# A change to a kernel

A Trainium2 kernel in Tile. Each change is traced through the code before it is run; then its result is given, and at the end why.

## The inputs

From the reference program:

~~~python
D_MODEL = 2048
BATCH = 1
SEQ = 1024
DEPTH = 1
ATT_HEAD_DIM = D_MODEL // 16
ATT_HEADS = 8
ATT_KV_HEADS = 2
ATT_WIDTH = ATT_HEADS * ATT_HEAD_DIM
ATT_KV_WIDTH = ATT_KV_HEADS * ATT_HEAD_DIM
WINDOW = 128
ATT_BLOCK = 128
ROPE_THETA = 10000.0
M_HEADS = 4
M_V_DIM = D_MODEL // 8
M_QK_DIM = M_V_DIM // 2
M_WIDTH = M_HEADS * M_V_DIM
M_QK_WIDTH = M_HEADS * M_QK_DIM
M_CHUNK = 64
MIX_WIDTH = ATT_WIDTH + M_WIDTH
IN_SIZES = (ATT_WIDTH, ATT_KV_WIDTH, ATT_KV_WIDTH, M_QK_WIDTH, M_QK_WIDTH, M_WIDTH, M_WIDTH, 4 * M_HEADS)
IN_WIDTH = ATT_WIDTH + 2 * ATT_KV_WIDTH + 2 * M_QK_WIDTH + 2 * M_WIDTH + 4 * M_HEADS
N_EXPERTS = 16
EXPERT_FF = D_MODEL // 2
CAPACITY_FACTOR = 2
EPS = 1e-6
kernel_name = "hymba_style_swa_mlstm_ec_moe_encoder"
_drawn_inputs = setup_inputs
def setup_inputs(seed: int = 0) -> dict:
    key = jax.random.key(seed)
    ks = jax.random.split(key, 16)
    f32 = jnp.float32
    nrm = lambda k, shape, scale: jax.random.normal(k, shape, f32) * scale
    f_bias = jnp.linspace(3.0, 6.0, M_HEADS, dtype=f32)
    gate_noise = nrm(ks[5], (DEPTH, 4, M_HEADS), 0.1)
    b_gates = gate_noise + jnp.stack([jnp.zeros((M_HEADS,), f32), jnp.zeros((M_HEADS,), f32), f_bias, f_bias])[None]
    return {
        "x": nrm(ks[0], (BATCH, SEQ, D_MODEL), 1.0),
        "c": nrm(ks[1], (BATCH, D_MODEL), 1.0),
        "w_ada": nrm(ks[2], (DEPTH, D_MODEL, 6 * D_MODEL), 0.5 * D_MODEL ** -0.5),
        "b_ada": nrm(ks[3], (DEPTH, 6 * D_MODEL), 0.01),
        "w_in": nrm(ks[4], (DEPTH, D_MODEL, IN_WIDTH), D_MODEL ** -0.5),
        "b_gates": b_gates,
        "q_gain": 1.0 + nrm(ks[6], (DEPTH, ATT_HEAD_DIM), 0.1),
        "k_gain": 1.0 + nrm(ks[7], (DEPTH, ATT_HEAD_DIM), 0.1),
        "sink": nrm(ks[8], (DEPTH, ATT_HEADS), 1.0),
        "m_gain": 1.0 + nrm(ks[9], (DEPTH, M_WIDTH), 0.1),
        "w_out": nrm(ks[10], (DEPTH, MIX_WIDTH, D_MODEL), MIX_WIDTH ** -0.5),
        "w_router": nrm(ks[11], (DEPTH, D_MODEL, N_EXPERTS), D_MODEL ** -0.5),
        "w_gate": nrm(ks[12], (DEPTH, N_EXPERTS, D_MODEL, EXPERT_FF), D_MODEL ** -0.5),
        "w_up": nrm(ks[13], (DEPTH, N_EXPERTS, D_MODEL, EXPERT_FF), D_MODEL ** -0.5),
        "w_down": nrm(ks[14], (DEPTH, N_EXPERTS, EXPERT_FF, D_MODEL), EXPERT_FF ** -0.5),
    }
def setup_inputs(seed=0):
    import zlib
    import numpy as np
    out = dict(_drawn_inputs(seed))
    spreads = {}
    factors = {'b_ada': 5.603, 'q_gain': 8.0, 'k_gain': 8.0, 'sink': 8.0, 'm_gain': 4.556}
    for name, (base, spread) in spreads.items():
        noise = np.random.default_rng([zlib.crc32(name.encode()), seed]).standard_normal(out[name].shape)
        drawn = base * np.exp(spread * noise) if base else spread * noise
        out[name] = __import__('jax').numpy.asarray(drawn.astype(out[name].dtype))
    for name, factor in factors.items():
        out[name] = (out[name] * factor).astype(out[name].dtype)
    return out
~~~

## The kernel

This version passes the check below. Parts that the changes do not touch are left out, as marked.

~~~python
import math
from contextlib import ExitStack, nullcontext
import numpy as np
import concourse.bass as bass
import concourse.tile as tile
from concourse import mybir
from concourse._compat import with_exitstack
F32 = mybir.dt.float32
F32R = mybir.dt.float32r
BF = mybir.dt.bfloat16
I32 = mybir.dt.int32
AF = mybir.ActivationFunctionType
OP = mybir.AluOpType
AX = mybir.AxisListType
PSUM = bass.MemoryType.PSUM
D = 2048
S = 1024
DH = 128
KT = D // 128
NT = S // 128
IN_W = 4624
AQ, AK, AV, MQ, MK, MV, MO, MG = 0, 1024, 1280, 1536, 2048, 2560, 3584, 4608
EPS = 1e-6
QSCALE = DH ** -0.5
BIG = 1e30
RING = 14
FIRST = [(i if i < 6 else i + 2, i) for i in range(8)] + [(10, 14), (11, 8), (12, 9), (13, 10), (14, 11),
                                                         (6, 15), (7, 16), (15, 12), (16, 13)]
RB = 1
XTB = 2
XTL = 2
XRB = 2
GROUPS = ((0, 4), (4, 6), (6, 8))
XL = 2
XB = ["acc", "acc", "t", "acc"]
PACE, PACEQ = 1.75, 0.5
YB = 5
NLO = 3
PACES = 1
XTN = 7
AEB = 3
PLAIN = tuple((cc, half) for cc in range(4) for half in range(2))
MIXED = ((0, 0), (2, 0), (0, 1), (2, 1), (1, 0), (3, 0), (1, 1), (3, 1))
DIRECT = ((0, 2), (0, 3))
FIRST_Q = (0, 2, 1, 3)
def _dram(nc, name, shape, dt=F32):
    return nc.dram_tensor(name, shape, dt, kind="Internal").ap()
def view(ap, offset, dims):
    return bass.AP(tensor=ap.tensor, offset=ap.offset + offset, ap=dims)
class Filler:
    def __init__(self):
        self.queue = []
    def add(self, gen):
        self.queue.append(gen)
    def step(self, n=1):
        while n and self.queue:
            try:
                next(self.queue[0])
                n -= 1
            except StopIteration:
                self.queue.pop(0)
    def drain(self):
        while self.queue:
            self.step()
@with_exitstack
def tile_kernel(ctx: ExitStack, tc: tile.TileContext, x, c, w_ada, b_ada, w_in, b_gates, q_gain, k_gain, sink,
# ... lines 67 to 72 left out
    qT_d = _dram(nc, "qT_d", (8, 128, S))
    kT_d = _dram(nc, "kT_d", (2, 128, S))
    v_d = _dram(nc, "v_d", (2, 128, NT, DH))
    mqT_d = _dram(nc, "mqT_d", (4, 128, S))
# ... lines 77 to 89 left out
    consts = ctx.enter_context(tc.tile_pool(name="consts", bufs=1))
    big = ctx.enter_context(tc.tile_pool(name="big", bufs=1))
    mc_cm = tc.tile_pool(name="mixconsts", bufs=1)
    mc = mc_cm.__enter__()
    wp_cm = tc.tile_pool(name="wp", bufs=3)
    wp = wp_cm.__enter__()
    psA = ctx.enter_context(tc.tile_pool(name="psA", bufs=4, space=PSUM))
    psB = ctx.enter_context(tc.tile_pool(name="psB", bufs=2, space=PSUM))
    def rsqrt(dst, src, tmp):
        nc.scalar.activation(tmp, src, AF.Ln)
        nc.scalar.activation(dst, tmp, AF.Exp, scale=-0.5)
        nc.vector.tensor_mul(tmp, dst, dst)
        nc.vector.tensor_mul(tmp, tmp, src)
        nc.vector.tensor_scalar(tmp, tmp, -0.5, 1.5, op0=OP.mult, op1=OP.add)
        nc.vector.tensor_mul(dst, dst, tmp)
    def bank(tag="s", pool=None, dt=F32):
        pool = pool or (psA if tag == "acc" else psB)
        return pool.tile([128, 512], dt, name=tag, tag=tag)
    ident = consts.tile([128, 128], F32, name="ident")
    nc.scalar.dma_start(ident, ident_in)
    ones = consts.tile([128, 128], F32, name="ones")
    nc.vector.memset(ones, 1.0)
    consts.tile([128, 32], F32, name="pad")
    cols = mc.tile([128, 108], F32, name="cols")
    b_col = cols[:, 0:96]
    sc1p = [mc.tile([128, 4], F32, name=f"sc1p{u}") for u in range(4)]
    sh1 = mc.tile([128, 16], F32, name="sh1")
    csil = mc.tile([128, 16], F32, name="csil")
    qg = mc.tile([128, 2], F32, name="qg")
    kg = mc.tile([128, 2], F32, name="kg")
    mean = mc.tile([128, 2], F32, name="mean")
# ... lines 121 to 123 left out
    gb = mc.tile([128, 1], F32, name="gb")
    nc.vector.memset(gb, 0.0)
    maskA = mc.tile([128, 384], F32, name="maskA", tag="maskA")
    sinkb = mc.tile([128, 8], F32, name="sinkb")
    mc.tile([128, 40], F32, name="pad")
    craw = mc.tile([128, 16], F32, name="craw")
    nc.gpsimd.dma_start(craw, view(c, 0, [[16, 128], [1, 16]]))
    ce = mc.tile([128, 16], F32, name="ce")
# ... lines 132 to 135 left out
    rows = mc.tile([108, 128], F32, name="rows")
# ... lines 137 to 144 left out
    nc.vector.tensor_scalar(qg, cols[:, 96:98], QSCALE, None, op0=OP.mult)
    nc.vector.tensor_copy(kg, cols[:, 98:100])
    ada_fill, att_fill = Filler(), Filler()
    nc.scalar.preload_act_table_set("natural_log_exp_and_others")
    mx_cm = tc.tile_pool(name="mx", bufs=1)
    mx = mx_cm.__enter__()
    hp = tc.tile_pool(name="hp", bufs=1)
    hpool = hp.__enter__()
    def quad(slot, dt=F32R):
        pool = hpool if slot > 4 else big if slot in (1, 2, 3) else mx
        return pool.tile([128, 4, S], dt, name=f"quad{slot}", tag=f"quad{slot}")
# ... lines 156 to 160 left out
    def ada_unit(pool, u, rows_at_once, eng, alu):
        acc = pool.tile([128, 512], F32, name="ada_acc", bufs=2 if pool is ae else 1)
        for j0 in range(0, 16, rows_at_once):
            t = pool.tile([128, rows_at_once, 512], F32, name="ada_w")
            eng.dma_start(t, view(w_ada, j0 * 6 * D + u * 512,
                                  [[16 * 6 * D, 128], [6 * D, rows_at_once], [1, 512]]))
            for j in range(rows_at_once):
                k = j0 + j
                if k == 0:
                    alu.tensor_scalar(acc, t[:, j], csil[:, 0:1], None, op0=OP.mult)
                else:
                    alu.scalar_tensor_tensor(acc, t[:, j], csil[:, k:k + 1], acc, op0=OP.mult, op1=OP.add)
            yield None
        yield acc
    def ada_col(pool, u, dst, bcol, plus, rows_at_once, eng, ps=None, alu=nc.vector):
        acc = None
        for acc in ada_unit(pool, u, rows_at_once, eng, alu):
            if acc is None:
                yield
        ps = bank("t") if ps is None else ps
        for b in range(4):
            nc.tensor.matmul(ps[:, b:b + 1], acc[:, b * 128:(b + 1) * 128], ones[:, 0:1], start=True, stop=True)
        nc.vector.scalar_tensor_tensor(dst, ps[:, 0:4], plus, bcol, op0=OP.add, op1=OP.add)
        yield
    def ada_row(pool, u, rows_at_once, eng):
        col = pool.tile([128, 4], F32, name="ada_c", bufs=2)
        yield from ada_col(pool, u, col, b_col[:, 4 * u:4 * u + 4], 0.0, rows_at_once, eng)
        ps = bank("t")
        nc.tensor.transpose(ps[0:4, 0:128], col, ident)
        row = pool.tile([4, 128], F32, name="ada_r", bufs=2)
        nc.vector.tensor_copy(row, ps[0:4, 0:128])
        eng.dma_start(view(mod_d, (u - 8) * 512, [[128, 4], [1, 128]]), row)
        yield
    ae_cm = tc.tile_pool(name="adae", bufs=AEB, side="right")
    ae = ae_cm.__enter__()
    ps_scale = bank("s")
    with tc.tile_pool(name="xp", bufs=1, side="right") as xp:
        epsc = xp.tile([128, 1], F32, name="epsc")
        nc.vector.memset(epsc, EPS)
        def x_scale(i):
            xt = []
            for q in range(2):
                xt.append(xp.tile([128, 1024], F32, name="xt", tag="xt", bufs=XTN))
                nc.sync.dma_start(xt[q], x[i * 128:(i + 1) * 128, q * 1024:(q + 1) * 1024])
            dg = xp.tile([128, 128], F32, name="dg", tag="dg", bufs=3)
            ss = xp.tile([128, 5], F32, name="ss", tag="ss", bufs=4)
            for q in range(2):
                sq = wp.tile([128, 1024], BF, name="ev", tag="ev", bufs=2)
                nc.scalar.activation(sq, xt[q], AF.Square, accum_out=ss[:, q:q + 1])
            nc.vector.tensor_scalar(ss[:, 4:5], ss[:, 0:1], ss[:, 1:2], 1.0 / D, op0=OP.add, op1=OP.mult)
            nc.scalar.activation(ss[:, 2:3], ss[:, 4:5], AF.Ln, bias=epsc)
            nc.vector.tensor_scalar(ss[:, 1:2], ss[:, 4:5], EPS, None, op0=OP.add)
            nc.scalar.activation(ss[:, 2:3], ss[:, 2:3], AF.Exp, scale=-0.5)
            nc.vector.tensor_scalar(ss[:, 3:4], ss[:, 2:3], ss[:, 2:3], ss[:, 1:2], op0=OP.mult, op1=OP.mult)
            nc.vector.tensor_scalar(ss[:, 3:4], ss[:, 3:4], -0.5, 1.5, op0=OP.mult, op1=OP.add)
            nc.vector.tensor_scalar(dg, ident, ss[:, 2:3], ss[:, 3:4], op0=OP.mult, op1=OP.mult)
            return xt, dg
        ahead = [x_scale(i) for i in range(XL)]
        for i in range(NT):
            if i + XL < NT:
                ahead.append(x_scale(i + XL))
            xt, dg = ahead[i]
            for q in range(4):
                ps = bank(XB[(4 * i + q) % len(XB)])
                for j in range(4):
                    k = 4 * q + j
                    nc.tensor.matmul(ps[:, j * 128:(j + 1) * 128], xt[q // 2][:, k % 8 * 128:(k % 8 + 1) * 128], dg, start=True, stop=True)
                p3 = ps.rearrange("p (j n) -> p j n", j=4)
                dst = hh4[q][:, :, i * 128:(i + 1) * 128]
                last_copy = nc.scalar.copy(dst, p3)
                nc.vector.tensor_sub(hl4[q][:, :, i * 128:(i + 1) * 128], p3, dst)
    ap_cm = tc.tile_pool(name="adap", bufs=2)
    ap = ap_cm.__enter__()
    bp_cm = tc.tile_pool(name="bias", bufs=1)
    bp = bp_cm.__enter__()
    gcol = mc.tile([128, 3, 64], F32, name="gcol")
    alb = mc.tile([128, 64], F32, name="alb")
    def gate_prep(pool):
        F, B = slice(0, 32), slice(32, 64)
        def t64(name, n=128, bufs=1):
            return pool.tile([64, n], F32, name=name, tag=name, bufs=bufs)
        gi, gf = t64("gi"), t64("gf")
        for dst, q in ((gi, 0), (gf, 2)):
            nc.sync.dma_start(dst, view(gate_d, 4 * q * S, [[128, 64], [1, 128]]))
        cur = t64("gs", bufs=2)
        nc.vector.tensor_scalar(cur, gf, 0.0, None, op0=OP.min)
        nc.scalar.activation(gf, gf, AF.Abs)
        nc.scalar.activation(gf, gf, AF.Exp, scale=-1.0)
        nc.vector.tensor_scalar(gf, gf, 1.0, None, op0=OP.add)
        nc.scalar.activation(gf, gf, AF.Ln)
        nc.vector.tensor_sub(cur, cur, gf)
        yield
        def scan(cur, op):
            s = 1
            while s < 128:
                nxt = t64("gs", bufs=2)
                nc.vector.tensor_tensor(nxt[F, s:], cur[F, s:], cur[F, :128 - s], op)
                nc.vector.tensor_copy(nxt[F, :s], cur[F, :s])
                nc.vector.tensor_tensor(nxt[B, :128 - s], cur[B, :128 - s], cur[B, s:], op)
                nc.vector.tensor_copy(nxt[B, 128 - s:], cur[B, 128 - s:])
                cur, s = nxt, 2 * s
            return cur
        cur = scan(cur, OP.add)
        b = t64("gb")
        nc.vector.tensor_copy(b, cur)
        yield
        a = t64("ga")
        nc.vector.tensor_sub(a, gi, b)
        M = scan(a, OP.max)
        red = t64("gr", 2)
        nc.vector.tensor_copy(red[F, 0:1], b[F, 127:128])
        nc.vector.tensor_copy(red[F, 1:2], M[F, 127:128])
        nc.vector.tensor_copy(red[B, 0:1], b[B, 0:1])
        nc.vector.tensor_copy(red[B, 1:2], M[B, 0:1])
        nc.sync.dma_start(view(red_d, 0, [[1, 64], [64, 2]]), red)
        rt = t64("grt", 16).rearrange("p (a c) -> p a c", a=2)
        for d in range(2):
            nc.sync.dma_start(rt[32 * d:32 * d + 4], view(red_d, 32 * d, [[8, 4], [64, 2], [1, 8]]))
        yield
        mp = t64("gmp", 9)
        nc.vector.memset(mp, 0.0)
        for i in range(8):
            nc.vector.scalar_tensor_tensor(mp[0:4, i + 1:i + 2], mp[0:4, i:i + 1], rt[0:4, 1, i:i + 1],
                                           rt[0:4, 0, i:i + 1], op0=OP.max, op1=OP.add)
            j = 7 - i
            nc.vector.scalar_tensor_tensor(mp[32:36, j:j + 1], mp[32:36, j + 1:j + 2], rt[32:36, 1, j:j + 1],
                                           rt[32:36, 0, j:j + 1], op0=OP.max, op1=OP.add)
        nc.sync.dma_start(view(mp_d, 0, [[8, 4], [1, 8]]), mp[0:4, 0:8])
        nc.sync.dma_start(view(mp_d, 32, [[8, 4], [1, 8]]), mp[32:36, 1:9])
        mcol = t64("gmc", 4)
        nc.sync.dma_start(mcol[:, 0:1], mp_d)
        yield
        nc.vector.tensor_scalar(M, M, mcol[:, 0:1], None, op0=OP.max)
        nc.sync.dma_start(M_d, M)
        nc.vector.tensor_max(mcol[:, 1:2], mcol[:, 0:1], red[:, 1:2])
        nc.vector.tensor_scalar(mcol[:, 2:3], mcol[:, 1:2], -1.0, None, op0=OP.mult)
        nc.scalar.activation(mcol[:, 3:4], mcol[:, 0:1], AF.Exp, bias=mcol[:, 2:3])
        nc.sync.dma_start(al_d, mcol[:, 3:4])
        e = t64("gf")
        nc.scalar.activation(e, M, AF.Exp, bias=mcol[:, 0:1], scale=-1.0)
        nc.sync.dma_start(e_d, e)
        nc.vector.tensor_add(b, b, M)
        nc.scalar.activation(b, b, AF.Exp, scale=-1.0)
        es = t64("gi")
        nc.scalar.activation(es, a, AF.Exp, bias=mcol[:, 2:3])
        nc.sync.dma_start(alb, view(al_d, 0, [[0, 128], [1, 64]]))
        yield
        ps = bank("t")
        for i, t in enumerate((a, b, es)):
            nc.tensor.transpose(ps[:, i * 64:(i + 1) * 64], t, ident[0:64, 0:64])
        nc.vector.tensor_copy(gcol.rearrange("p a b -> p (a b)"), ps[:, 0:192])
        yield
    def paired(t, x, put):
        return t.rearrange("p (x h d) -> p x h d" if put else "p (h x d) -> p x h d", x=2, h=2)[:, x]
    def split(raw, kt, width, scale, perm=False):
        n = raw.shape[1]
        hi = wp.tile([128, n, width], F32R, name="w_hi", tag="w_hi")
        lo = wp.tile([128, n, width], F32R, name="w_lo", tag="w_lo")
        if scale is None:
            nc.scalar.copy(hi, raw)
            nc.vector.tensor_sub(lo, raw, hi)
            return hi, lo
        for j in range(n):
            k = kt + j
            s = scale[k // 4][:, k % 4:k % 4 + 1]
            r, h, l = raw[:, j, :width], hi[:, j], lo[:, j]
            parts = [(r, h, l)]
            if perm:
                parts = [(paired(r, x, False), paired(h, x, True), paired(l, x, True)) for x in range(2)]
            for r, h, l in parts:
                nc.scalar.mul(h, r, s)
                nc.vector.scalar_tensor_tensor(l, r, s, h, op0=OP.mult, op1=OP.subtract)
        return hi, lo
    def bias_step(accv, raw, kt):
        for j in range(raw.shape[1]):
            s = sh1[:, kt + j:kt + j + 1]
            if kt + j == 0:
                nc.vector.tensor_scalar(accv, raw[:, j], s, None, op0=OP.mult)
            else:
                nc.vector.scalar_tensor_tensor(accv, raw[:, j], s, accv, op0=OP.mult, op1=OP.add)
    def load_w(pool, col0, width, kt, n, name, bufs=None):
        raw = pool.tile([128, n, width], F32, name=name, tag=name, bufs=bufs)
        nc.sync.dma_start(raw, view(w_in, kt * 128 * IN_W + col0, [[IN_W, 128], [128 * IN_W, n], [1, width]]))
        return raw
    def bias_cols(accv, nsub, perm=False):
        if perm:
            acc0, accv = accv, bp.tile([128, 256], F32, name="accq", tag="accq", bufs=1)
            for x in range(2):
                nc.scalar.copy(paired(accv, x, True), paired(acc0, x, False))
        ps = bank("t")
        for sub in range(nsub):
            nc.tensor.matmul(ps[:, sub:sub + 1], accv[:, sub * 128:(sub + 1) * 128], ones[:, 0:1],
                             start=True, stop=True)
        col = mc.tile([128, 2], F32, name="bcol", tag="bcol", bufs=4)
        nc.scalar.copy(col[:, 0:nsub], ps[:, 0:nsub])
        return col
    def mm3(ps, ah, al, bh, bl, start, stop):
        nc.tensor.matmul(ps, ah, bh, start=start, stop=False)
        nc.tensor.matmul(ps, ah, bl, start=False, stop=False)
        return nc.tensor.matmul(ps, al, bh, start=False, stop=stop)
    def accv_tile(width):
        t = bp.tile([128, 512], F32, name="accv", tag="accv", bufs=2)
        return t[:, 0:width]
    def block_T(col0, evac, shifted=True, before=None, pace=PACE, perm=False):
        nsub = 2
        accs = [[bank("acc") for _ in range(2)] for _ in range(nsub)]
        accv = accv_tile(nsub * 128) if shifted else None
        col = None
        for kk in range(8):
            kt = 2 * kk
            if before:
                before(kk)
            raw = load_w(wp, col0, 256, kt, 2, "w_raw", bufs=4)
            if shifted:
                bias_step(accv, raw, kt)
                if kk == 7:
                    col = bias_cols(accv, nsub, perm)
            hi, lo = split(raw, kt, nsub * 128, sc1p, perm)
            for sub in range(nsub):
                for half in range(2):
                    for j in range(2):
                        cs = slice(sub * 128, (sub + 1) * 128)
                        ts = slice(half * 512, (half + 1) * 512)
                        mm3(accs[sub][half], hi[:, j, cs], lo[:, j, cs], hh[kk][:, j, ts], hl[kk][:, j, ts],
                            kt + j == 0, kt + j == KT - 1)
            ada_fill.step(int((kk + 1) * pace) - int(kk * pace))
            att_fill.step(1 + kk % 2)
        for half in range(2):
            for sub in range(nsub):
                evac(sub, half, accs[sub][half], col[:, sub:sub + 1] if shifted else None)
    def ev_tile():
        return wp.tile([128, 512], F32, name="ev", tag="ev", bufs=2)
    def block_N(col0, dst):
        accv = accv_tile(512)
        brow = bp.tile([128, 512], F32, name="brow", tag="brow", bufs=1)
        for th in range(2):
            accs = [bank("acc") for _ in range(4)]
            for kt in range(KT):
                raw = load_w(wp, col0, 512, kt, 1, "w_raw", bufs=4)
                hi, lo = split(raw, kt, 512, sc1p)
                if th == 0:
                    bias_step(accv, raw, kt)
                    if kt == KT - 1:
                        ps = bank("t")
                        nc.tensor.matmul(ps, ones, accv, start=True, stop=True)
                        nc.scalar.copy(brow, ps)
                for tt in range(4):
# ... lines 408 to 410 left out
                if kt % 2:
                    ada_fill.step(1 + (kt % 8 == 3))
                    att_fill.step(1 + (kt % 4 == 3))
            for tt in range(4):
                o = ev_tile()
# ... lines 416 to 418 left out
    def keep(base):
        def evac(sub, half, ps, col):
            o = ev_tile()
            nc.scalar.copy(o, ps)
            nc.scalar.dma_start(raw_d[base + 2 * sub + half], o)
        return evac
    def scale_unit(kk):
        if kk % 2 == 0:
            u = kk // 2
            for _ in ada_col(ae, 4 + u, sc1p[u], b_col[:, 16 + 4 * u:20 + 4 * u], 1.0, 2, nc.sync, ps_scale[:, 4 * u:4 * u + 4]):
                pass
    block_T(AK, keep(0), shifted=False, before=scale_unit, perm=True)
    for u in range(4):
        ada_fill.add(ada_col(ae, u, sh1[:, 4 * u:4 * u + 4], b_col[:, 4 * u:4 * u + 4], 0.0, 2, nc.sync))
    block_T(AV, keep(4), shifted=False, pace=3)
    with tc.tile_pool(name="early", bufs=1, side="right") as ep:
        graw = ep.tile([128, KT, 16], F32, name="graw")
        nc.scalar.dma_start(graw, view(w_in, MG, [[IN_W, 128], [128 * IN_W, KT], [1, 16]]))
        zero = ep.tile([128, 128], F32, name="zero")
        nc.gpsimd.memset(zero, 0.0)
        gw = ep.tile([128, KT, 128], F32R, name="gw")
# ... lines 440 to 458 left out
    def with_shift(col0, width, base, evac, perm=False):
        nsub = max(width // 128, 1)
        accv = accv_tile(width)
        for kk in range(8):
            t = ap.tile([128, 2, 512], F32, name="ada_w")
            raw = t[:, :, 0:width]
            nc.sync.dma_start(raw, view(w_in, kk * 256 * IN_W + col0, [[IN_W, 128], [128 * IN_W, 2], [1, width]]))
            bias_step(accv, raw, 2 * kk)
            if kk % 2:
                yield
        if width < 128:
            acc16, accv = accv, bp.tile([128, 128], F32, name="accp", tag="accp", bufs=1)
            nc.vector.memset(accv, 0.0)
            for g in range(4):
                nc.vector.tensor_copy(accv[:, 32 * g:32 * g + 4], acc16[:, 4 * g:4 * g + 4])
        col = bias_cols(accv, nsub, perm)
        if width < 128:
            nc.vector.tensor_add(col[:, 0:1], col[:, 0:1], gb)
        yield
        for half in range(2):
            for sub in range(nsub):
                t = ev_tile()
                nc.sync.dma_start(t, raw_d[base + 2 * sub + half])
                if width < 128:
                    t2 = ev_tile()
                    nc.sync.dma_start(t2[0:112], raw_d[base + half, 16:128])
                    nc.vector.tensor_add(t[0:112], t[0:112], t2[0:112])
                evac(sub, half, t, col[:, sub:sub + 1])
                yield
    rope = {}
    def head_evac(gain, base):
        ys, y2s = {}, {}
        def evac(sub, half, ps, col):
            rp = rope["pool"]
            y = ys[sub, half] = rp.tile([128, 512], F32, name="y", tag="y", bufs=YB)
            nc.scalar.activation(y, ps, AF.Identity, bias=col)
            y2 = y2s[sub] = ev_tile()
            nc.scalar.activation(y2, y, AF.Square)
            if sub == 0:
                return
            if half == 0:
                y2s["ps"] = bank("s")
            pss = y2s["ps"]
            for i in range(4):
                for x in range(2):
                    nc.tensor.matmul(pss[:, 8 * half + 2 * i:8 * half + 2 * i + 2], y2s[x][:, i * 128:(i + 1) * 128], mean,
                                     start=x == 0, stop=x == 1)
            if half == 0:
                return
            cs, sn = rope["cos"], rope["sin"]
            r = rp.tile([128, 3, 16], F32, name="r", tag="r", bufs=2)
            nc.vector.tensor_scalar(r[:, 0], pss[:, 0:16], EPS, None, op0=OP.add)
            rsqrt(r[:, 1], r[:, 0], r[:, 2])
            for half in range(2):
                ts = slice(half * 512, (half + 1) * 512)
                rb = rp.tile([128, 8, 64], F32, name="rb", tag="rb", bufs=RB)
                nc.scalar.copy(rb, r[:, 1, 8 * half:8 * half + 8, None].to_broadcast([128, 8, 64]))
                pr = bank("s")
                for b in range(4):
                    nc.tensor.transpose(pr[:, b * 128:(b + 1) * 128],
                                        rb[:, 2 * b:2 * b + 2].rearrange("p h d -> p (h d)"), ident)
                y = [ys[x, half] for x in range(2)]
                for x in range(2):
                    nc.vector.scalar_tensor_tensor(y[x], y[x], gain[:, x:x + 1], pr, op0=OP.mult, op1=OP.mult)
                for x in range(2):
                    a = rp.tile([128, 512], F32, name="a", tag="a", bufs=2)
                    b = rp.tile([128, 512], F32, name="b", tag="b", bufs=2)
                    nc.gpsimd.tensor_mul(a, y[x], cs[:, ts])
                    nc.vector.tensor_mul(b, y[1 - x], sn[:, ts])
                    (nc.gpsimd.tensor_add if x else nc.gpsimd.tensor_sub)(a, a, b)
                    for h in range(2):
                        nc.sync.dma_start(base(h)[64 * x:64 * x + 64, ts], a[64 * h:64 * h + 64])
        return evac
    def gate_evac(sub, half, ps, col):
        nc.scalar.activation(ps, ps, AF.Identity, bias=col)
        for q in range(4):
            nc.sync.dma_start(gate_d[4 * q:4 * q + 4, half * 512:(half + 1) * 512], ps[32 * q:32 * q + 4])
    def v_evac(sub, half, ps, col):
        rp = rope["pool"]
        nc.scalar.activation(ps, ps, AF.Identity, bias=col)
        pv = bank("s")
        for b in range(4):
            nc.tensor.transpose(pv[:, b * 128:(b + 1) * 128], ps[:, b * 128:(b + 1) * 128], ident)
        o = rp.tile([128, 512], F32, name="a", tag="a", bufs=2)
        nc.vector.tensor_copy(o, pv)
        nc.sync.dma_start(v_d[sub, :, half * 4:half * 4 + 4, :], o)
    for u in range(8, 24):
        ada_fill.add(ada_row(ap, u, 2, nc.sync))
    with tc.tile_pool(name="rope", bufs=1, side="right") as rp:
        with tc.issue_after(last_copy.ins):
            for g in range(4):
                nc.scalar.dma_start(gb[32 * g:32 * g + 4], view(b_gates, 4 * g, [[1, 4], [1, 1]]))
            nc.scalar.dma_start(maskA, near)
            nc.scalar.dma_start(sinkb, view(sink, 0, [[0, 128], [1, 8]]))
        cosS = rp.tile([128, S], F32, name="cosS")
        nc.scalar.dma_start(cosS, cosT)
        sinS = rp.tile([128, S], F32, name="sinS")
        nc.scalar.dma_start(sinS, sinT)
        rope.update(pool=rp, cos=cosS, sin=sinS)
        att_fill.add(with_shift(MG, 16, 8, gate_evac))
        att_fill.add(gate_prep(rp))
        att_fill.add(with_shift(AV, 256, 4, v_evac))
        att_fill.add(with_shift(AK, 256, 0, head_evac(kg, lambda h: kT_d[h]), True))
        for b in range(4):
            block_T(AQ + 256 * b, head_evac(qg, lambda h, b=b: qT_d[2 * b + h]), perm=True, pace=PACEQ)
        att_fill.drain()
    at_cm = tc.tile_pool(name="att", bufs=2, side="right")
    at = at_cm.__enter__()
    def attention():
        for g in range(2):
            kT = at.tile([128, S], F32, name="kT", tag="kT", bufs=1)
            nc.sync.dma_start(kT, kT_d[g])
            vS = at.tile([128, NT, DH], F32, name="vS", tag="vS", bufs=1)
            nc.sync.dma_start(vS, v_d[g])
            for n in range(NT):
                lo, hi = max(n - 1, 0), min(n + 2, NT)
                nk = (hi - lo) * 128
                m0 = (lo - (n - 1)) * 128
                q = at.tile([128, 4, 128], F32, name="q", tag="q")
                nc.sync.dma_start(q, view(qT_d, 4 * g * 128 * S + n * 128, [[S, 128], [128 * S, 4], [1, 128]]))
                yield
                st = at.tile([128, 5, 4], F32, name="st", tag="st")
                P = []
                for h in range(4):
                    ps = bank("s")
                    nc.tensor.matmul(ps[:, 0:nk], q[:, h], kT[:, lo * 128:hi * 128], start=True, stop=True)
                    p = at.tile([128, 384], F32, name="P", tag="P", bufs=4)
                    nc.vector.tensor_tensor_reduce(p[:, 0:nk], ps[:, 0:nk], maskA[:, m0:m0 + nk], 1.0,
                                                   sinkb[:, 4 * g + h:4 * g + h + 1], op0=OP.add, op1=OP.max,
                                                   accum_out=st[:, 0, h:h + 1])
                    P.append(p)
                    if h % 2:
                        hs = slice(h - 1, h + 1)
                        nc.vector.tensor_scalar(st[:, 1, hs], st[:, 0, hs], -1.0, None, op0=OP.mult)
                        nc.vector.tensor_sub(st[:, 2, hs], sinkb[:, 4 * g + h - 1:4 * g + h + 1], st[:, 0, hs])
                        nc.scalar.activation(st[:, 2, hs], st[:, 2, hs], AF.Exp)
                        for e in (h - 1, h):
                            nc.scalar.activation(P[e][:, 0:nk], P[e][:, 0:nk], AF.Exp, bias=st[:, 1, e:e + 1],
                                                 accum_out=st[:, 3, e:e + 1])
                        nc.vector.tensor_add(st[:, 3, hs], st[:, 3, hs], st[:, 2, hs])
                        nc.vector.reciprocal(st[:, 4, hs], st[:, 3, hs])
                        for e in (h - 1, h):
                            nc.scalar.mul(P[e][:, 0:nk], P[e][:, 0:nk], st[:, 4, e:e + 1])
                        yield
                PT = []
                for b in range(hi - lo):
                    pp = bank("t")
                    for h in range(4):
                        nc.tensor.transpose(pp[:, h * 128:(h + 1) * 128], P[h][:, b * 128:(b + 1) * 128], ident)
                    t = at.tile([128, 512], F32, name="PT", tag="PT", bufs=3)
                    if b == 1:
                        nc.vector.tensor_copy(t, pp)
                    else:
                        nc.scalar.copy(t, pp)
                    PT.append(t)
                    yield
                po = bank("t")
                for b in range(hi - lo):
                    nc.tensor.matmul(po, vS[:, lo + b], PT[b], start=b == 0, stop=b == hi - lo - 1)
                o = at.tile([128, 4, 128], F32, name="ao", tag="ao", bufs=1)
                nc.scalar.copy(o.rearrange("p h t -> p (h t)"), po)
                nc.sync.dma_start(view(mix_d, 4 * g * 128 * S + n * 128, [[S, 128], [128 * S, 4], [1, 128]]), o)
                yield
    for b in range(2):
        def mk_evac(sub, half, ps, col, b=b):
            o = ev_tile()
            nc.scalar.activation(o, ps, AF.Identity, bias=col)
            nc.scalar.dma_start(mkT_d[2 * b + sub, :, half * 512:(half + 1) * 512], o)
        def mq_evac(sub, half, ps, col, b=b):
            o = ev_tile()
            nc.vector.tensor_scalar(o, ps, col, QSCALE, op0=OP.add, op1=OP.mult)
            nc.scalar.dma_start(mqT_d[2 * b + sub, :, half * 512:(half + 1) * 512], o)
        block_T(MK + 256 * b, mk_evac)
        if b == 0:
            att_fill.add(attention())
        block_T(MQ + 256 * b, mq_evac)
    for b in range(2):
        block_N(MV + 512 * b, lambda t, b=b: mv_d[t * 128:(t + 1) * 128, b * 512:(b + 1) * 512])
    last_sigmoid = [None]
    for b in range(4):
        def mo_evac(sub, half, ps, col, b=b):
            o = ev_tile()
            last_sigmoid[0] = nc.scalar.activation(o, ps, AF.Sigmoid, bias=col)
            nc.scalar.dma_start(smo_d[2 * b + sub, :, half * 512:(half + 1) * 512], o)
        block_T(MO + 256 * b, mo_evac)
    att_fill.drain()
    ada_fill.drain()
    with tc.issue_after(last_sigmoid[0].ins):
# ... lines 647 to 654 left out
    def mix_tile(k, raw=None):
        if raw is None:
            raw = work[:, 2 + k % 2]
            nc.sync.dma_start(raw, mix_d[k])
        for i in range(2):
            h, l = (t[:, k % 8] for t in parts4[i])
            r = raw[:, i * 512:(i + 1) * 512]
            nc.scalar.copy(h, r)
            nc.vector.tensor_sub(l, r, h)
        return [[t[:, k % 8] for t in p] for p in parts4]
    raw_load = [None]
    def out_block(tg, nb, mixes, k0, accs=None, tts=range(4)):
# ... lines 667 to 670 left out
        for k in range(8):
            raw = wp.tile([128, 1, 512], F32, name="w_raw", tag="w_raw", bufs=4)
# ... lines 673 to 684 left out
    def mlstm(ml):
        msk = ml.tile([128, 2, 128], F32, name="msk", tag="msk", bufs=1)
        nc.sync.dma_start(msk, after)
        for h in range(4):
            qT = ml.tile([128, S], F32, name="mqT", tag="mqT")
            nc.sync.dma_start(qT, mqT_d[h])
            kT = ml.tile([128, S], F32, name="mkT", tag="mkT")
            nc.sync.dma_start(kT, mkT_d[h])
            V = ml.tile([128, NT, 257], F32, name="mV", tag="mV")
            nc.sync.dma_start(V[:, :, 0:256], view(mv_d, h * 256, [[1024, 128], [128 * 1024, NT], [1, 256]]))
            nc.gpsimd.memset(V[:, :, 256:257], 1.0)
            E = ml.tile([128, 2, S], F32, name="mE", tag="mE", bufs=1)
            nc.sync.dma_start(E, view(M_d, h * S, [[0, 128], [4 * S, 2], [1, S]]))
            qe = ml.tile([128, 2, S], F32, name="mqe", tag="mqe", bufs=1)
            nc.sync.dma_start(qe, view(e_d, h * S, [[0, 128], [4 * S, 2], [1, S]]))
            smo = ml.tile([128, 2, S], F32, name="msm", tag="msm")
            nc.sync.dma_start(smo, view(smo_d, 2 * h * 128 * S, [[S, 128], [128 * S, 2], [1, S]]))
            ke = ml.tile([128, 2, S], F32, name="mke", tag="mke")
            C = ml.tile([128, 2, NT, 257], F32, name="mC", tag="mC")
            hs = ml.tile([128, NT, 256], F32, name="mh", tag="mh")
            st = ml.tile([128, 8, NT], F32, name="mst", tag="mst", bufs=2)
# ... lines 706 to 730 left out
            for i in range(NT - 1):
                for d in range(2):
# ... lines 733 to 735 left out
                    pu = bank("s" if d else "t")
                    nc.tensor.matmul(pu[:, 0:257], ke[:, d, c * 128:(c + 1) * 128], V[:, c], start=True, stop=True)
                    if i == 0:
                        nc.vector.tensor_copy(C[:, d, n], pu[:, 0:257])
# ... lines 740 to 743 left out
            for g in range(2):
                hf = slice(g * 512, (g + 1) * 512)
                pq = bank("s")
                for i in range(4):
                    cs = slice((4 * g + i) * 128, (4 * g + i + 1) * 128)
                    nc.tensor.matmul(pq[:, i * 128:(i + 1) * 128], kT[:, cs], qT[:, cs], start=True, stop=True)
                for d in range(2):
                    nc.vector.tensor_mul(E[:, d, hf], E[:, d, hf], pq)
                yield
            for c in range(NT):
                cs = slice(c * 128, (c + 1) * 128)
                pn = []
                for d in range(2):
                    p = bank("s" if d else "t")
                    inter = c > 0 if d == 0 else c < NT - 1
                    nc.tensor.matmul(p[:, 0:257], E[:, d, cs], V[:, c], start=True, stop=not inter)
                    if inter:
                        nc.tensor.matmul(p[:, 0:257], qe[:, d, cs], C[:, d, c], start=False, stop=True)
                    pn.append(p)
                    nc.vector.tensor_copy(st[:, d, c:c + 1], p[:, 256:257])
# ... lines 764 to 768 left out
                t1 = ml.tile([128, 256], F32, name="mt1", tag="mt1", bufs=2)
# ... lines 770 to 796 left out
    with tc.tile_pool(name="ml", bufs=1, side="right") as ml:
# ... lines 798 to 815 left out
    rt = ctx.enter_context(tc.tile_pool(name="route", bufs=1, side="right"))
    ew = ctx.enter_context(tc.tile_pool(name="ew", bufs=8, side="right"))
    chunks, left, extra = {}, [], []
    def order(e, w):
        return MIXED if e + w == 0 else PLAIN
# ... lines 821 to 827 left out
    def load_next(eng=nc.sync):
# ... lines 829 to 831 left out
        n, slot = FIRST[n] if n < len(FIRST) else (n, (n - len(FIRST)) % RING)
# ... lines 833 to 837 left out
        if slot < 8:
            raw = ew.tile([128, 2, 1024], F32, name="ew", tag="ew")
# ... lines 840 to 845 left out
    o3_cm = tc.tile_pool(name="o3", bufs=2, side="right")
    o3 = o3_cm.__enter__()
    rw = mc.tile([128, 384], F32, name="maskA", tag="maskA")
# ... lines 849 to 851 left out
    ridx = o3.tile([32, 1], I32, name="ridx", bufs=1)
# ... lines 853 to 857 left out
    mcols = o3.tile([128, 32], F32, name="mcols", bufs=1)
    nc.vector.tensor_copy(mcols, pt[:, 0:32])
    pr = rt.tile([128, KT, 16], F32, name="hits", tag="hits", bufs=2)
    nc.vector.tensor_mul(pr, wr, mcols[:, 0:16, None].to_broadcast([128, KT, 16]))
    prs = o3.tile([128, 16], F32, name="prs", bufs=1)
    nc.vector.tensor_reduce(prs, pr.rearrange("p k e -> p e k"), axis=AX.X, op=OP.add)
    pt = bank("t")
    nc.tensor.matmul(pt[:, 0:16], ones, prs, start=True, stop=True)
    lbias = o3.tile([128, 16], F32, name="lbias", bufs=1)
    nc.vector.tensor_copy(lbias, pt[:, 0:16])
    nc.vector.tensor_scalar(mcols[:, 16:32], mcols[:, 16:32], 1.0, None, op0=OP.add)
    nc.vector.tensor_mul(wr, wr, mcols[:, 16:32, None].to_broadcast([128, KT, 16]))
    wr2 = o3.tile([128, KT, 32], F32R, name="wr2", bufs=1)
    nc.scalar.copy(wr2[:, :, 0:16], wr)
    nc.vector.tensor_sub(wr2[:, :, 16:32], wr, wr2[:, :, 0:16])
    fold = o3.tile([32, 16], F32, name="fold", bufs=1)
    nc.vector.tensor_add(fold, ident[0:32, 0:16], ident[0:32, 16:32])
    lgT = o3.tile([32, 4, 128], F32, name="lgT", bufs=1)
    sh2x = rt.tile([128, 16], F32, name="sh2x")
    sc2x = rt.tile([128, 16], F32, name="sc2x")
# ... lines 878 to 880 left out
    def borrowed(pool, name):
        t = pool.tile([128, D], F32, name=name, tag=name)
        extra.append(t.rearrange("p (a b) -> p a b", a=2))
    borrowed(rt, "g2b")
    ssq = o3.tile([128, NT, 4], F32, name="ssq", bufs=1)
    rs = rt.tile([128, 4, NT], F32, name="rs")
    aff = rt.tile([128, NT, 16], F32, name="aff")
    place = rt.tile([128, NT, 2], BF, name="place")
    info = rt.tile([128, NT, 16, 6], BF, name="info")
    rem = o3.tile([128, 4, 16], F32, name="rem", bufs=1)
    rrem = o3.tile([128, 4], F32, name="rrem", bufs=1)
    rpart = o3.tile([128, 4, 3], BF, name="rpart", bufs=1)
    iot = rt.tile([128, 128], F32, name="iot")
    nc.gpsimd.iota(iot, pattern=[[1, 128]], base=0, channel_multiplier=0, allow_small_or_imprecise_dtypes=True)
    pcol = o3.tile([128, 1], F32, name="pcol", bufs=1)
    nc.gpsimd.iota(pcol, pattern=[[0, 1]], base=0, channel_multiplier=1, allow_small_or_imprecise_dtypes=True)
    for i in range(NT):
        nc.gpsimd.memset(place[:, i, 0:1], float(128 * i))
        nc.gpsimd.tensor_copy(place[:, i, 1:2], pcol)
    before = rt.tile([128, 128], BF, name="before")
    nc.gpsimd.memset(before, 1.0)
    nc.gpsimd.affine_select(before, before, pattern=[[-1, 128]], compare_op=OP.is_gt, fill=0.0, base=0,
                            channel_multiplier=1)
    r_fill = Filler()
    def affinities(g):
# ... lines 906 to 910 left out
        L = aff[:, gs]
        ps = bank("t")
        for i in range(n):
            nc.tensor.matmul(ps[:, i * 16:(i + 1) * 16], lgT[:, (gs.start + i) % 4], fold, start=True, stop=True)
        nc.vector.tensor_mul(L, ps[:, 0:n * 16].rearrange("p (t e) -> p t e", e=16),
                             rs[:, 2, gs, None].to_broadcast([128, n, 16]))
# ... lines 917 to 936 left out
    def spread(e, t0, t1):
        ps = bank("s")
        for i in range(t0, t1):
            nc.tensor.transpose(ps[:, (i - t0) * 128:(i - t0 + 1) * 128], aff[:, i, e:e + 1].to_broadcast([128, 128]),
                                ident)
        return ps
    def count(cnt, e, i, row, own, t0, t1, c):
        a = aff[:, i, e:e + 1]
        def add(part, op, c):
            hits = rt.tile([128, 512], BF, name="hits", bufs=2)
            nc.vector.tensor_scalar(hits[:, part], row[:, part], a, 0.0, op0=op, op1=OP.add,
                                    accum_out=cnt[:, i, c:c + 1])
# ... lines 949 to 955 left out
        hits = rt.tile([128, 512], BF, name="hits", bufs=2)
        nc.vector.scalar_tensor_tensor(hits[:, 0:128], row[:, k:k + 128], a, before, op0=OP.is_equal, op1=OP.mult,
                                       accum_out=cnt[:, i, 2:3])
    def rank(cnt, e, groups, g):
        t0, t1 = groups[g]
        for h in range(g + 1):
            row = spread(e, *groups[h])
            for i in range(0 if h == g else t0, t1):
                own = groups[h][0] <= i < groups[h][1]
                count(cnt, e, i, row, own, *groups[h], 3 + (h if i >= groups[h][1] else h - 1))
                yield
    cnt = rt.tile([128, NT, 5], F32, name="cnt")
    nc.gpsimd.memset(cnt, 0.0)
    def run(gen):
        for _ in gen:
            pass
    split_x = [None]
    def residual(t, nb, xr):
# ... lines 974 to 976 left out
        xh = o3.tile([128, 512], F32R, name="xTh", bufs=XTB)
        xl = o3.tile([128, 512], F32R, name="xTl", bufs=XTL)
        split_x[0] = nc.scalar.copy(xh, ps)
        nc.vector.tensor_sub(xl, ps, xh)
        sq = rt.tile([128, 512], BF, name="hits", bufs=2)
# ... lines 982 to 993 left out
    for tg, nb, tts in [(tg, nb, range(4)) for tg in range(2) for nb in range(4)][:-1] + [(1, 3, (0, 1)), (1, 3, (2, 3))]:
# ... lines 995 to 998 left out
        for k, accs in enumerate(out_block(tg, nb, mixes, 8, held if first_block else None, tts)):
# ... lines 1000 to 1003 left out
            if 4 <= k < 4 + len(tts):
# ... lines 1005 to 1008 left out
                else:
                    xr = o3.tile([128, 512], F32, name="xr", bufs=XRB)
# ... lines 1011 to 1014 left out
        for xr, acc in zip(pre, accs):
# ... lines 1016 to 1050 left out
    tp = ctx.enter_context(tc.tile_pool(name="top", bufs=1, side="right"))
    tri = tp.tile([128, 128], BF, name="tri")
    nc.gpsimd.memset(tri, 1.0)
    nc.gpsimd.affine_select(tri, tri, pattern=[[1, 128]], compare_op=OP.is_ge, fill=0.0, base=0, channel_multiplier=-1)
    onb = tp.tile([128, 128], BF, name="onb")
    nc.gpsimd.memset(onb, 1.0)
    slot = tp.tile([128, NT, 16], F32, name="slot")
    left.append(quad(2, F32))
    mo_p = ctx.enter_context(tc.tile_pool(name="moe", bufs=1))
    borrowed(mo_p, "y")
    borrowed(mo_p, "hT")
    mo_p.tile([128, 24], F32, name="pad")
# ... lines 1063 to 1067 left out
    def select(tp):
        flip = tp.tile([128, 128], F32, name="flip")
# ... lines 1070 to 1072 left out
        buf = tp.tile([64, 256], F32, name="affT")
        best = tp.tile([64, 128], F32, name="best")
# ... lines 1075 to 1088 left out
        while n > 16:
# ... lines 1090 to 1092 left out
            bT = tp.tile([128, 32], F32, name="bT")
            nc.scalar.copy(bT[:, 0:n], pt[:, n:2 * n])
            pr = bank("s")
            nc.tensor.matmul(pr[0:n, 0:128], bT[:, 0:n], flip, start=True, stop=True)
            top = tp.tile([32, 128], F32, name="top", bufs=2)
            chain.append(nc.vector.tensor_max(top[0:n], best[0:n], pr[0:n, 0:128]))
            yield
            d = 64
            while n == 32 and d:
                a, nxt = top, tp.tile([32, 128], F32, name="top", bufs=2)
# ... lines 1103 to 1108 left out
        least = tp.tile([16, 1], F32, name="least")
# ... lines 1110 to 1113 left out
        ge = tp.tile([128, NT + 1, 2, 16], BF, name="ge")
# ... lines 1115 to 1119 left out
        ppv = pp[:, 0:256].rearrange("p (i a e) -> p i a e", a=2, e=16)
        nc.tensor.matmul(pp[:, 0:288], tri, ge.rearrange("p i a e -> p (i a e)"), start=True, stop=False)
        for j in range(NT):
            if j + 1 < NT:
# ... lines 1124 to 1127 left out
        rk = tp.tile([128, NT, 2, 16], F32, name="rk")
# ... lines 1129 to 1132 left out
    def prep(e, p):
        oh = mo_p.tile([128, NT, 128], BF, name="oh")
# ... lines 1135 to 1143 left out
        mt = mo_p.tile([128, 12], F32, name="mt", bufs=3)
        idx = mo_p.tile([128, 1], I32, name="idx", bufs=3)
        xg = mo_p.tile([128, D], F32, name="xg")
        def gather(to, rows, at):
            return nc.gpsimd.indirect_dma_start(out=to, out_offset=None, in_=rows,
                                                in_offset=bass.IndirectOffsetOnAxis(ap=at[:, :1], axis=0))
# ... lines 1150 to 1153 left out
        else:
            for q in FIRST_Q:
                at = mo_p.tile([128, 1], I32, name=f"idx{q}")
# ... lines 1157 to 1172 left out
    def tokens_T(p, after=None, first=False):
        p["xh"], p["xl"], p["tmp"] = {}, {}, {}
        for q in FIRST_Q if first else range(4):
            xh = mo_p.tile([128, 4, 128], F32R, name=f"xh{q}")
            xl = mo_p.tile([128, 4, 128], F32R, name=f"xl{q}")
            ps = bank("t")
            tmp = mo_p.tile([128, 512], F32, name="xtmp", bufs=2)
# ... lines 1180 to 1197 left out
    def chunk(e, w, cc, half, direct=False):
# ... lines 1199 to 1202 left out
        for j in range(2):
# ... lines 1204 to 1206 left out
            hi = mo_p.tile([128, 1024], F32R, name="ehi", bufs=4)
            lo = mo_p.tile([128, 1024], F32R, name="elo", bufs=NLO)
# ... lines 1209 to 1221 left out
        acc, (first, last) = p["acc"][w], (order(e, w)[0], order(e, w)[-1])
# ... lines 1223 to 1233 left out
    def gated(p):
        yt = p["y"] = mo_p.tile([128, D], F32, name="y", tag="y")
        for q in range(2):
            nc.scalar.activation(yt[:, q * 512:(q + 1) * 512], p["acc"][0][q], AF.Silu)
    def hidden(p):
        yt, p["hid"] = p["y"], []
        for q in range(2):
            hid = yt[:, 1024 + q * 512:1024 + (q + 1) * 512]
            nc.vector.tensor_mul(hid.rearrange("t (j p) -> t p j", j=4),
                                 p["acc"][1][q].rearrange("t (p j) -> t p j", j=4),
                                 yt[:, q * 512:(q + 1) * 512].rearrange("t (p j) -> t p j", j=4))
            p["hid"].append(hid)
    def hidden_T(p):
        p["hh"], p["hl"] = [], []
        hT = mo_p.tile([128, 2, 2, 4, 128], F32R, name="hT", tag="hT")
# ... lines 1249 to 1259 left out
    def down(e, p, side):
        y = p["y"]
        if not g2b:
            g2b.append(rt.tile([128, D], F32, name="g2b", tag="g2b"))
# ... lines 1264 to 1283 left out
    first.drain()
    first.add(tokens_T(P[0], first=True))
    first.drain()
    run(select(tp))
# ... lines 1288 to 1332 left out
_INS = ["x", "c", "w_ada", "b_ada", "w_in", "b_gates", "q_gain", "k_gain", "sink", "m_gain", "w_out", "w_router",
# ... lines 1334 to 1343 left out
    after = np.stack([np.where(t >= s, 0.0, BIG), np.where(t <= s, 0.0, BIG)], 1).astype(f)
# ... lines 1345 to 1348 left out
def bind(nc, inputs):
    arrays, args = {}, []
    given = [(n, np.ascontiguousarray(inputs[n])) for n in _INS] + list(_constants().items())
    for name, a in given:
        a = np.ascontiguousarray(a)
        arrays[f"in_{name}_dram"] = a
        args.append(nc.dram_tensor(f"in_{name}_dram", a.shape, mybir.dt.from_np(a.dtype), kind="ExternalInput").ap())
    args.append(nc.dram_tensor("out_0_dram", (1, S, D), F32, kind="ExternalOutput").ap())
    return arrays, args
def kernel(**inputs):
    import concourse.bacc as _bacc
    from concourse.bass_utils import run_bass_kernel_spmd as _run
    nc = _bacc.Bacc("TRN2", target_bir_lowering=False, num_devices=1)
    arrays, args = bind(nc, inputs)
    with tile.TileContext(nc, schedule_with_timeline_sim=True) as tc:
        tile_kernel(tc, *args)
    r = _run(nc, [arrays], core_ids=[0])
    return r.results[0]["out_0_dram"]
~~~

## The check

Each version is built for the chip and then run in the instruction-level simulator with its race detector on. The run must end, and the outputs must be finite and agree with the reference within bounds. A version can fail by a data race, a semaphore race, a deadlock, NaN or inf, wrong values, a read of memory that it has not written, or a refusal by the build. The simulator fills memory that was never written with NaN and refuses most reads of bytes that still belong to an earlier tile. Tile gives a tile its slot at its first write; tiles of one tag take their slots in the order in which the code first writes them, while other ready work may be reordered; a deadlock over slots is found when the kernel is built. The race detector takes semaphore waits and drains, with what follows from them, as order. Queue order serves between TensorE's matmuls and transposes, except in the row-tile case below; on another engine it does not order a compute instruction's write after an earlier compute instruction's read, whatever the distance. It also counts as data races, when nothing orders them, two engines on one PSUM bank and 32-partition quadrant, reads included; two matmuls from different row tiles of one tiling mode into one bank and quadrant; and two Pool instructions in which different Q7 cores both read or both write the same 16 partitions, the cores being counted from each operand's start partition. A wait on an engine's compute instruction covers its earlier compute instructions. Most reads of SBUF or PSUM bytes last written under another tensor's name are refused, padding included.

## Change 1, to the kernel above

~~~diff
--- before.py
+++ after.py
@@ -242,6 +242,7 @@
         gi, gf = t64("gi"), t64("gf")
         for dst, q in ((gi, 0), (gf, 2)):
             nc.sync.dma_start(dst, view(gate_d, 4 * q * S, [[128, 64], [1, 128]]))
+        yield
         cur = t64("gs", bufs=2)
         nc.vector.tensor_scalar(cur, gf, 0.0, None, op0=OP.min)
         nc.scalar.activation(gf, gf, AF.Abs)
@@ -276,7 +277,8 @@
         rt = t64("grt", 16).rearrange("p (a c) -> p a c", a=2)
         for d in range(2):
             nc.sync.dma_start(rt[32 * d:32 * d + 4], view(red_d, 32 * d, [[8, 4], [64, 2], [1, 8]]))
-        yield
+        for _ in range(3):
+            yield
         mp = t64("gmp", 9)
         nc.vector.memset(mp, 0.0)
         for i in range(8):
@@ -289,7 +291,8 @@
         nc.sync.dma_start(view(mp_d, 32, [[8, 4], [1, 8]]), mp[32:36, 1:9])
         mcol = t64("gmc", 4)
         nc.sync.dma_start(mcol[:, 0:1], mp_d)
-        yield
+        for _ in range(3):
+            yield
         nc.vector.tensor_scalar(M, M, mcol[:, 0:1], None, op0=OP.max)
         nc.sync.dma_start(M_d, M)
         nc.vector.tensor_max(mcol[:, 1:2], mcol[:, 0:1], red[:, 1:2])
@@ -304,7 +307,8 @@
         es = t64("gi")
         nc.scalar.activation(es, a, AF.Exp, bias=mcol[:, 2:3])
         nc.sync.dma_start(alb, view(al_d, 0, [[0, 128], [1, 64]]))
-        yield
+        for _ in range(3):
+            yield
         ps = bank("t")
         for i, t in enumerate((a, b, es)):
             nc.tensor.transpose(ps[:, i * 64:(i + 1) * 64], t, ident[0:64, 0:64])
~~~

### Trace

1. The hunks, all inside `gate_prep`.
 - Hunk 1: one `yield` added after the loads of `gi` and `gf`.
 - Hunk 2: the `yield` after the loads of `rt` becomes three.
 - Hunk 3: the `yield` after `mcol[:, 0:1]` is loaded becomes three.
 - Hunk 4: the `yield` after the load of `alb` becomes three.
 No shape, tag, bank or operand changes. What moves is the code order of everything queued on `att_fill` against the four AQ blocks.

2. Does hunk 1 leave `gi` or `gf` exposed? Their tags `gi` and `gf` belong to `rope` and are written again only by `e = t64("gf")` and `es = t64("gi")`, later in the same generator. AQ code names neither. Tile tracks the load before `tensor_scalar(cur, gf, ...)`. It closes.

3. Do hunks 2 to 4 strand a shared slot inside `gate_prep`? Tiles live across them are `a`, `b`, `M`, `red`, `rt`, `mcol`, `es`, all on tags of this generator alone. The only bank, `ps = bank("t")`, is taken after the last added yield and is emptied by `tensor_copy(gcol...)` before the final one. It closes.

4. Schedule of the queue. `Filler.step` decrements only on a yield; `StopIteration` pops and continues. `att_fill.step(1 + kk % 2)` gives 1,2,1,2,1,2,1,2 = 12 yields per `block_T`, so the AQ blocks end their loops after yields 12, 24, 36 and 48. Each then runs its four evacs.
 - `with_shift(MG, 16, ...)`: 4 (odd `kk`) + 1 + 2 halves = 7.
 - `gate_prep`: before, 6; now 1+1+1+1+3+3+3+1. The plain ones need recounting in the next step.

5. Correction to that sum: the yields are the new one (1), after `cur` (1), after `b` (1), after `rt` (3), after `mcol` (3), after `alb` (3), final (1). That is 13, seven more than 6.
 - `with_shift(AV, 256, ...)`: 4 + 1 + 4 = 9. AK: also 9.
 - Before: MG 1–7, gates 8–13, AV 14–22, AK 23–31.
 - After: MG 1–7, gates 8–20, AV 21–29, AK 30–38. All 38 fit within 48.

6. Block end 12 falls within the gates: private tags only. Block end 24 falls after the AV accumulation of `kk` = 7: AV holds one `accv`, of two. Block 2's own `accv` is finished at its `bias_cols`, and block 3 takes that slot. AV's `bias_cols` comes at yield 25. Two live, two slots; this closes.

7. Block end 36. AK yields 30–33 accumulate and 34 makes `col`. Evac order is `for half` outside `for sub`: 35 is (sub 0, half 0), 36 is (sub 1, half 0), 37 is (0, 1), 38 is (1, 1). So AK is stopped halfway through `head_evac` while the third AQ block (b = 2) runs its evacs. Before the change those four were yields 28–31, wholly inside block 3's loop.

8. What does the halted AK hold? `y = ys[sub, half] = rp.tile([128, 512], F32, name="y", tag="y", bufs=YB)` was written for (0,0) and (1,0). They are last read by `scalar_tensor_tensor(y[x], ...)`, `gpsimd.tensor_mul(a, y[x], ...)` and `vector.tensor_mul(b, y[1 - x], ...)`, which run only past `if half == 0: return`, in yield 38. It also holds one `s` bank in `y2s["ps"]`.

9. Do block 3's evacs fit? They use the same `rp` and tag `y`, with `YB = 5`. Their four `y` writes come in code order before AK's remaining two.
 - Slots 1 and 2: AK (0,0), (1,0).
 - Slots 3, 4, 5: AQ (0,0), (1,0), (0,1).
 - AQ (1,1) needs a sixth.
 Could an AQ tile be freed first? All rope work reads `rb`, from `r[:, 1]`, from `pss[:, 0:16]`; columns 8–15 come from half 1 and need `y2` of sub 1, half 1, which is the Square of the missing `y`. No.
 Could an AK tile be freed first? That needs AK (0,1) and (1,1), whose first writes on tag `y` come after AQ (1,1) in code order, and Tile keeps one tag's first writes in that order. No. The wait is a cycle: six live tiles over five slots.

10. Is the `s` ring a second fault? AK holds one of two banks; AQ `pss` takes the other and is read by the `tensor_scalar` into `r[:, 0]` before `pr = bank("s")`, so it can be released. That alone would not block. The `ev` tiles of AK's half 0 are consumed by the matmuls of yield 36, so they also free.

11. Weighing: hunks are harmless in data, and nothing reads unwritten bytes. The seven extra yields put the third AQ block's evacs between AK's second and third evac, and tag `y` runs out with every holder waiting on a later tile. No reordering can avoid it, since first writes of one tag keep code order. The forecast is a deadlock over slots, found when the kernel is built.

Verdict before the run: it deadlocks (chance of passing: 3 in 100).

### Result

The version deadlocked.

~~~text
DeadlockException: Deadlock detected!
Tile maskA_11457 (needed by I-11458, InstDMACopy from kernel.py::854) is waiting for a slot of tag 'maskA' (without tag= or offset=, a tile's tag is its name) of pool 'mixconsts' (bufs=1); all of that tag's slots are held by maskA_93.
Tile quad0_8886 (needed by I-8894, InstDMACopy from kernel.py::672) is waiting for a slot of tag 'quad0' (without tag= or offset=, a tile's tag is its name) of pool 'mx' (bufs=1); all of that tag's slots are held by quad0_120.
Tile y_3042 (needed by I-3043, InstActivation from kernel.py::498) is waiting for a slot of tag 'y' (without tag= or offset=, a tile's tag is its name) of pool 'rope' (bufs=5); all of that tag's slots are held by y_3002, y_3008, y_3021, y_3025, y_3038.
Tile w_hi_3309 (needed by I-3311, InstActivation from kernel.py::335) is waiting for a slot of tag 'w_hi' (without tag= or offset=, a tile's tag is its name) of pool 'wp' (bufs=3); all of that tag's slots are held by w_hi_3117, w_hi_3161, w_hi_3271.
Tile w_raw_3465 (needed by I-3466, InstDMACopy from kernel.py::347) is waiting for a slot of tag 'w_raw' (without tag= or offset=, a tile's tag is its name) of pool 'wp' (bufs=4); all of that tag's slots are held by w_raw_3305, w_raw_3347, w_raw_3385, w_raw_3427.
Tile ada_w_3776 (needed by I-3777, InstDMACopy from kernel.py::165) is waiting for a slot of tag 'ada_w' (without tag= or offset=, a tile's tag is its name) of pool 'adap' (bufs=2); all of that tag's slots are held by ada_w_3734, ada_w_3772.
Tile ada_acc_3733 (needed by I-3736, InstTensorScalarPtr from kernel.py::170) is waiting for a slot of tag 'ada_acc' (without tag= or offset=, a tile's tag is its name) of pool 'adap' (bufs=1); all of that tag's slots are held by ada_acc_2883.
[cut]
~~~

## Trying a fix

Step 9 found it: y_3002 and y_3008 are AK's half 0, y_3021, y_3025 and y_3038 the third AQ block's tiles, y_3042 its (1, 1). The repair must keep AK's four evacs on one side of block end 36.

~~~diff
--- before.py
+++ after.py
@@ -563,4 +563,5 @@
         att_fill.add(gate_prep(rp))
         att_fill.add(with_shift(AV, 256, 4, v_evac))
+        att_fill.add(iter(range(2)))
         att_fill.add(with_shift(AK, 256, 0, head_evac(kg, lambda h: kT_d[h]), True))
         for b in range(4):
~~~

Two empty steps move AK to yields 32–40: its column ends at 36 and its evacs are 37–40, inside the fourth AQ block. Across end 36 only its `bcol` tile is live, at most three of four. `accv` needs two slots, AV having left its own at 25. No space is added, and 40 fits within 48. A left-out interaction or a second hidden deadlock is the remaining risk, and it looks small. Chance of passing: 90 in 100.

The patched version passed the check.

The check passed, so AK's evacuations at yields 37–40 no longer meet the third AQ block's; the run does not show those counts, and the patched version was not run on a chip. The patch cures the fault. It keeps every added yield; AK's nine steps come two later and still all lie inside the AQ blocks. "The repair must keep AK's four evacs on one side" is too strong: a sixth `y` slot, if `rope` had room, would also break the cycle.

## Why change 1 failed

The deciding rule, stated by the check, is that first writes of one tag keep code order; with the code's `YB = 5` a suspended generator's tiles count against the block's own. Before the change AK's four evacuations lay inside the third AQ block's loop (yields 25–36), so no block end fell among them. Nothing but that count protected them.

On a chip. The build stops while the instructions are being ordered, so no program exists and nothing reaches a chip.

The trace in hindsight. The verdict was right, by the right cause. Steps 7 to 9 decided it: the halt after yield 36, the two held AK tiles, and the sixth tile over five slots.

Step 4 is false in "now 1+1+1+1+3+3+3+1", which sums to 14; the true list is 1+1+1+3+3+3+1 = 13, as step 5 corrects.

Step 2 is false in "written again only by" as to `gf`: four in-place operations (Abs, Exp, `tensor_scalar`, Ln) also write it before `e`. Step 1 is too wide in "everything queued on `att_fill`": MG keeps yields 1–7. Step 3's list of live tiles leaves out `alb`, which is loaded before hunk 4's yields and sits in pool `mixconsts` on a tag of its own. None of these changes anything for the fault.

The counts of steps 4 and 5 take `att_fill` as empty when MG is added, which left-out lines could alter. The patched version passed with a patch that rests on the same counts.

To carry over. When yields are added to, or moved in, a generator stepped inside fixed-length blocks, recount which yield lands on each block boundary. Then check whether that generator or a later one is halted there holding slots of a tag that the block's own evacuation also fills.
